# A change to a kernel

A Trainium2 kernel in raw Bass. Each change is traced through the code before it is run; then its result is given, and at the end why.

## The inputs

From the reference program:

~~~python
D_MODEL = 1024
BATCH = 1
SEQ = 256
DEPTH = 1
HEAD_DIM = 128
HEADS_PER_GROUP = 4
DILATED_GROUPS = ((128, 1), (512, 4), (2048, 16))
N_GROUPS = 3
N_ATTN_HEADS = N_GROUPS * HEADS_PER_GROUP
ATTN_QKV_WIDTH = N_ATTN_HEADS * HEAD_DIM
ATTN_OUT_WIDTH = HEADS_PER_GROUP * HEAD_DIM
BAND_BLOCK = 128
LRU_WIDTH = D_MODEL
LRU_HEADS = 4
LRU_HEAD_DIM = LRU_WIDTH // LRU_HEADS
CONV_WIDTH = 4
LRU_C = 8.0
D_FF = 2816
REL_BUCKETS = 32
REL_MAX_DISTANCE = 2048
NORM_EPS = 1e-6
N_BRANCHES = 2
W_IN_COLS = 3 * ATTN_QKV_WIDTH + 2 * LRU_WIDTH + N_BRANCHES * D_MODEL
GRID_W = 64
CTX_LEN = 256
MIX_WIDTH = D_MODEL
RWKV_WIDTH = MIX_WIDTH // 2
HEAD_SIZE = 64
RWKV_HEADS = RWKV_WIDTH // HEAD_SIZE
FNET_WIDTH = MIX_WIDTH - RWKV_WIDTH
FNET_GROUPS = 8
FNET_GROUP_W = FNET_WIDTH // FNET_GROUPS
DECAY_LORA = 64
ICLR_LORA = 64
GATE_LORA = 128
N_DIR = 2
SHIFT_WIDTH = 3 * RWKV_WIDTH + N_DIR * (DECAY_LORA + ICLR_LORA + GATE_LORA)
IN_WIDTH = SHIFT_WIDTH + FNET_WIDTH
TOP_K = 4
def setup_inputs(seed=0):
    out = dict(first_inputs(seed))
    for name, value in second_inputs(seed + 1).items():
        if name != "x":
            out[name + "_2"] = value
    return out
def setup_inputs(seed=0):
    import zlib
    import numpy as np
    out = dict(_drawn_inputs(seed))
    spreads = {}
    factors = {'lru_b_x': 8.0,
     'lru_b_a': 8.0,
     'ffn2_norm_post': 3.153,
     'b_ada_2': 3.713,
     'w2_decay_2': 8.0,
     'a0_2': 3.046,
     'a2_iclr_2': 3.723,
     'r_k_2': 6.254,
     'k_k_2': 3.706,
     'k_a_2': 3.397,
     'gn_g_2': 8.0,
     'gn_b_2': 32.005,
     'b_fno_2': 26.88,
     'b_router_2': 26.603,
     'b1_2': 27.597,
     'b2_2': 8.0,
     'ln2_b_2': 2.806,
     'ln1_b_2': 2.717}
    for name, (base, spread) in spreads.items():
        noise = np.random.default_rng([zlib.crc32(name.encode()), seed]).standard_normal(out[name].shape)
        drawn = base * np.exp(spread * noise) if base else spread * noise
        out[name] = __import__('jax').numpy.asarray(drawn.astype(out[name].dtype))
    for name, factor in factors.items():
        out[name] = (out[name] * factor).astype(out[name].dtype)
    return out
~~~

## The kernel

This version passes the check below. Parts that the changes do not touch are left out, as marked.

~~~python
import math
from contextlib import ExitStack
import concourse.bass as bass
from concourse import mybir
import numpy as np
F32 = mybir.dt.float32
I32 = mybir.dt.int32
U32 = mybir.dt.uint32
ALU = mybir.AluOpType
ACT = mybir.ActivationFunctionType
AX = mybir.AxisListType.X
P = 128
D = 1024
KD = D // P
S = 256
# ... lines 16 to 32 left out
BS = 128
# ... lines 34 to 101 left out
def shape_constants():
# ... lines 103 to 107 left out
    cols["ident"] = np.eye(P)
# ... lines 109 to 111 left out
        before = (r < c) if d == 0 else (r > c)
# ... lines 113 to 117 left out
        before = (ic < jc) if d == 0 else (ic > jc)
        cols[f"pair{d}"] = np.concatenate([before, before | (ic == jc)], 1)
        after = (ic > jc) if d == 0 else (ic < jc)
# ... lines 121 to 132 left out
    for tt in range(TT):
# ... lines 134 to 137 left out
    cols["slots"] = np.tile(1 + np.arange(3 * BS)[None], (P, 1))
# ... lines 139 to 147 left out
    for n, a in cols.items():
        names[n] = (at, a.shape[1])
        at += a.shape[1]
# ... lines 151 to 167 left out
NCONST = CONST_BLOB.shape[1]
# ... lines 169 to 209 left out
def build(nc, x, out):
    with ExitStack() as ctx:
# ... lines 212 to 229 left out
        def sb(name, shape, dt=F32):
            return ctx.enter_context(nc.sbuf_tensor(name, shape, dt))
# ... lines 232 to 238 left out
        ps = ctx.enter_context(nc.psum_tensor("ps", [P, 8, 512], F32))
        shear = nc.dram_tensor("shear", [NHD, P, EXT], F32, kind="Internal")
        def k_(name, lo=0, n=None, rows=P):
            pos, w = CONST_AT[name]
            return const[0:rows, pos + lo:pos + lo + (w if n is None else n)]
        ident = k_("ident")
        def col(name, i=0, n=1):
            return cols[:, COL_AT[name] + i:COL_AT[name] + i + n]
        def area(base, sizes, start=0, limit=None):
            res, pos = [], start
            for shape in sizes:
                n = int(np.prod(shape[1:]))
                v = base[0:shape[0], pos:pos + n]
                if len(shape) == 3:
                    v = v.rearrange("p (a b) -> p a b", b=shape[2])
                elif len(shape) == 4:
                    v = v.rearrange("p (a b c) -> p a b c", b=shape[2], c=shape[3])
# ... lines 256 to 369 left out
        def root_ahead_act(a):
            a.activation(stat[:, 63:64], k_("ident", 0, 1), ACT.Sqrt)
# ... lines 372 to 392 left out
        def pre_scale_dve(d, tag, tt):
# ... lines 394 to 397 left out
            d.tensor_scalar(diag[:, tt, :], ident, r, None, ALU.mult).then_inc(*up("diag"))
# ... lines 399 to 574 left out
        def setup_pe(pe):
            pe.wait_ge(*at("row0_in", 16))
            pe.wait_ge(*at("const_in", 16))
            pe.transpose(ps[:, 7, 0:8], rows[0:8, 0, :], k_("ident", 0, 8, 8)).then_inc(*up("cols_tp"))
        def setup_end_pe(pe):
            pe.wait_ge(*at("rows_in_a", 16 * (ROWS_ACT - 1)))
            pe.wait_ge(*at("rows_in_p", 16 * (len(COLUMN_ROWS) - ROWS_ACT)))
            pe.transpose(ps[:, 2, 0:ROWS_A], rows[0:ROWS_A, 0, :], k_("ident", 0, ROWS_A, ROWS_A))
            pe.transpose(ps[:, 2, P:P + ROWS_B], rows[0:ROWS_B, 1, :], k_("ident", 0, ROWS_B, ROWS_B)).then_inc(*up("cols_tp"))
# ... lines 584 to 664 left out
        def attn_pe(pe):
# ... lines 666 to 669 left out
            for i in range(HG + 1):
# ... lines 671 to 681 left out
                if i:
                    j = i - 1
                    for qt in range(TT):
# ... lines 685 to 687 left out
                        for b in range(3 * (qt + 1)):
                            ins = pe.transpose(banks(3 + qt, 1 + qt)[:, b * P:(b + 1) * P],
                                                   prob[:, j % 2, SPAN[qt][0] + b * P:SPAN[qt][0] + (b + 1) * P], ident)
# ... lines 691 to 998 left out
        def ada_pe(pe, i):
# ... lines 1000 to 1004 left out
            for c in range(3):
                t = 3 * i + c
                for m in ada_both(i):
                    ins = pe.matmul(ps[:, 2, 2 * t + m:2 * t + m + 1], ada_sum[:, i % 2, m, c * P:(c + 1) * P], k_("ones", 0, 1), start=True, stop=True)
            ins.then_inc(*up("w_used"))
        def ctx_pe(pe, q):
# ... lines 1011 to 1013 left out
            for a in range(2):
                for tt in range(TT):
                    ins = pe.transpose(ps[:, 3, a * S + tt * P:a * S + (tt + 1) * P], ctxt[:, tt, (2 * q + a) * P:(2 * q + a + 1) * P], ident)
# ... lines 1017 to 1064 left out
        def gate_rows_pe(pe):
            pe.wait_ge(*at("modT", 2))
            for i, t in enumerate((16, 40)):
                ins = pe.transpose(ps[0:KD, 2, i * P:(i + 1) * P], modT[:, t:t + KD, 0], ident)
# ... lines 1069 to 1120 left out
        def in2_pe(pe):
            for b in range(4):
                tt, k0 = b // 2, 4 * (b % 2)
                pe.wait_ge(*at("lat_x", tt + 1))
                for k in range(4):
                    ins = pe.transpose(ps[:, b, k * P:(k + 1) * P], h[:, tt, (k0 + k) * P:(k0 + k + 1) * P], ident)
# ... lines 1127 to 1151 left out
        def in2_shift_act(a):
            a.wait_ge(*at("cmu", 3))
            for t in IN2:
                i = t[1]
                if i == 18:
                    a.activation(stat[:, 63:64], k_("ident", 0, 1), ACT.Tanh)
# ... lines 1158 to 1215 left out
        def spectrum_pe(pe):
            pe.wait_ge(*at("p_read", 20))
            for i in range(8):
# ... lines 1219 to 1221 left out
                pe.matmul(ps[:, 4 + i % 4, 0:2 * P], fT[:, f, tt * P:(tt + 1) * P], k_("dft_c"), start=True, stop=True).then_inc(*up("xcs_mm"))
        def positions_pe(pe):
            pe.wait_ge(*at("xcs", 8))
            for f in range(4):
                for tt in range(TT):
                    for part, name in ((0, f"dft_t{tt}"), (1, f"dft_s{tt}")):
                        ins = pe.matmul(ps[:, 4 + f, 0:S], XCS[:, tt, f, part * P:(part + 1) * P], k_(name),
# ... lines 1229 to 1247 left out
        VISITS = []
# ... lines 1249 to 1258 left out
        id64 = k_("ident64")
# ... lines 1260 to 1275 left out
        def evacuated(e, sec, g):
            groups = GROUPS[sec][:g + 1]
            if groups[-1][1] == 1:
                e.wait_ge(*at("tok_k", TOK_K[sec] + sum(what == 1 for _, what in groups)))
            else:
                e.wait_ge(*at("tok_a", TOK_A[sec] + sum(what != 1 for _, what in groups)))
        def section_pe(pe, sec):
# ... lines 1283 to 1285 left out
            for g, (i, what) in enumerate(GROUPS[sec]):
# ... lines 1287 to 1289 left out
                if what == "g":
                    _, dr, tl = VISITS[4 + i]
                    pe.wait_ge(*at("gate_lora", 1))
                    ins = pe.matmul(o, pT[:, 14 + dr, S + tl * P:S + (tl + 1) * P], g2g[:, dr, :], start=True, stop=True)
                else:
                    c0 = sec * S + i * P
                    for t in range(4):
                        ins = pe.transpose(o[:, t * P:(t + 1) * P], pT[:, 4 * what + t, c0:c0 + P], ident)
# ... lines 1298 to 1350 left out
        def sums_pe(pe, v):
# ... lines 1352 to 1356 left out
            for b, name in ((2, "exc"), (3, "inc")):
                pe.matmul(ps[:, b, :], k_(f"cum_{name}{dr}"), sgm, start=True, stop=True).then_inc(*up("cums"))
        def sums_end_pe(pe, v):
# ... lines 1360 to 1362 left out
            pe.matmul(ps[:, 0, :], k_(f"cum_rem{dr}"), sgm, start=True, stop=True).then_inc(*up("cums"))
            for q in range(HP):
                ins = pe.matmul(ps[:, 1, 2 * q:2 * q + 2], sgm[:, q * P:(q + 1) * P], k_("chunks"), start=True, stop=True)
            ins.then_inc(*up("cums"))
        def turn_pe(pe, v, names):
            row = {"A": (2, AXs[v % 2][:, 0, :], "A"), "B": (3, Bt, "R" if lat(v) else "K"), "K": (0, Kt, "P"), "R": (1, Rt, "C")}
            for name in names:
# ... lines 1370 to 1372 left out
                for q in range(HP):
                    ins = pe.transpose(ps[:, b, q * P:(q + 1) * P], src[:, q * P:(q + 1) * P], ident)
# ... lines 1375 to 1399 left out
        def known_pe(pe, v):
            sec, _, tl = VISITS[v]
# ... lines 1402 to 1450 left out
        def gains_pe(pe, v):
            sec, _, tl = VISITS[v]
# ... lines 1453 to 1475 left out
        def within_pe(pe, v):
            sec, _, tl = VISITS[v]
# ... lines 1478 to 1601 left out
        def sums_act(a, v):
            dr, q = VISITS[v][1], v % 2
            a.wait_ge(*at("cums", 4 * v + 1))
            a.activation(AXs[q][:, 0, :], ps[:, 2, :], ACT.Exp, bias=k_(f"base{dr}", 0, 1)).then_inc(*up("ex"))
            a.wait_ge(*at("cums", 4 * v + 2))
            a.activation(Kt, ps[:, 3, :], ACT.Exp, bias=k_(f"base{dr}", 2, 1), scale=-1.0).then_inc(*up("ex"))
        def sums_end_act(a, v):
            dr, q = VISITS[v][1], v % 2
            if lat(v):
                a.activation(Rt, ps[:, 3, :], ACT.Exp, bias=k_(f"base{dr}", 1, 1)).then_inc(*up("ex"))
            a.wait_ge(*at("cums", 4 * v + 3))
            a.activation(BK[q][:, 1, :], ps[:, 0, :], ACT.Exp, bias=k_(f"base{dr}", 3, 1)).then_inc(*up("ex"))
            a.wait_ge(*at("cums", 4 * v + 4))
            a.activation(pcs[q], ps[:, 1, 0:2 * HP].rearrange("p (q c) -> p q c", c=2), ACT.Exp, bias=k_("base_all")).then_inc(*up("ex"))
# ... lines 1616 to 1694 left out
        def rwkv_pool(p):
            for v in range(NV):
                p.wait_ge(*at("Mb", 2 * v + 2))
                for l in range(NL):
# ... lines 1699 to 1701 left out
                    p.tensor_tensor(ME[:, (n % 2) * RH:(n % 2 + 1) * RH, :], MbT[v % 2][:, 0, :, :],
                                    k_(f"lev{LEVELS[l]}").unsqueeze(1).to_broadcast([P, RH, HN]), ALU.mult).then_inc(*up("ME"))
# ... lines 1704 to 1738 left out
        def masks_dve(d, v):
            sec, dr, tl = VISITS[v]
            q, wd = v % 2, 2 if lat(v) else 1
            pair = k_(f"pair{dr}").rearrange("p (a n) -> p a n", n=HN)[:, 0:wd, :].unsqueeze(2).to_broadcast([P, wd, HP, HN])
# ... lines 1743 to 1750 left out
            d.tensor_tensor(TI[q][:, 0, :, :].rearrange("p (b q) n -> p b q n", b=2), halves(2, 0).rearrange("p b (q n) -> p b q n", n=HN),
                            k_(f"first{dr}").unsqueeze(1).unsqueeze(1).to_broadcast([P, 2, HP, HN]), ALU.mult).then_inc(*up("dve_own"))
            d.wait_ge(*now("Mb"))
            d.tensor_tensor(TI[q][:, 1, :, :], MbT[q][:, 0, :, :], k_("lev1").unsqueeze(1).to_broadcast(every), ALU.mult).then_inc(*up("dve_own"))
# ... lines 1755 to 1874 left out
            rows_dve(d, 0)
            masks_dve(d, 0)
            decay_dve(d, 1)
            remaining_dve(d, 0)
            for v in range(NV + 1):
                this, before, after = v < NV, v > 0, v + 1 < NV
                out_ = before and lat(v - 1)
                if not before:
                    section_dve(d, 1)
                if this:
                    level_dve(d, v, 0)
                if v == NV:
                    output_dve(d, v - 2)
                if before:
                    decayed_dve(d, v - 1)
                    local_dve(d, v - 1)
                if v == NV:
                    output_ahead_dve(d, v - 1)
                elif before and v - 2 >= 4:
                    output_dve(d, v - 2)
                if v == 1:
                    unit_keys_dve(d, 1, 0)
                if v == 2:
                    unit_keys_dve(d, 1, 1)
                if v == 3:
                    unit_keys_end_dve(d, 1)
                if this:
                    level_dve(d, v, 1)
                if after:
                    rates_dve(d, v + 1)
                if this:
                    if lat(v):
                        bonus_dve(d, v)
                    level_dve(d, v, 2)
                if out_:
                    centre_dve(d, v - 1)
                if after:
                    rows_dve(d, v + 1)
                if this:
                    level_dve(d, v, 3)
                if after and lat(v + 1):
                    read_row_dve(d, v + 1)
                if out_:
                    spread_dve(d, v - 1)
                if this:
                    if lat(v):
                        bonus_end_dve(d, v)
                    level_dve(d, v, 4)
                if after:
                    masks_dve(d, v + 1)
                if v + 2 < NV:
                    decay_dve(d, v + 2)
                if after:
                    remaining_dve(d, v + 1)
                if out_ and v < NV:
                    norm_dve(d, v - 1)
            output_last_dve(d, NV - 1)
        def load_moe(e):
            def get(dst, src, name="moe_const"):
                e.dma_start(dst, src).then_inc(sems(name), 16)
            def out2(lo, hi):
                get(ringf[:, lo[0]:lo[1]].rearrange("p (k n) -> p k n", n=D),
                    x["w_out_2"][0, hi[0] * P:hi[1] * P, :].rearrange("(k p) n -> p k n", p=P), "out2_in")
            e.wait_ge(*at("S", 8))
            out2((0, 2 * D), (0, 2))
            e.wait_ge(*at("rows_out", 32))
            e.wait_ge(*at("al_sum", NV))
            for i in range(2):
                get(rowb[:, i, :], rows_dram.ap()[i].partition_broadcast(P), f"gate_in{i}")
            get(wr, x["w_router_2"][0].rearrange("(k p) n -> p k n", p=P))
            get(brb, x["b_router_2"][0].partition_broadcast(P))
            get(b2s, x["b2_2"][0])
            for q in range(4):
                get(b1q[q * NE:(q + 1) * NE, :], x["b1_2"][0, :, q * 512:(q + 1) * 512])
            get(ln1g, x["ln1_g_2"][0].partition_broadcast(P))
            get(ln1b, x["ln1_b_2"][0].partition_broadcast(P))
            e.wait_ge(*at("y", 3))
            out2((5120, 5120 + 6 * D), (2, KD))
        def load_last(p):
            p.wait_ge(*at("acc0", 2))
# ... lines 1955 to 1960 stand in the diff
            fourier_out_pe(pe, 0, (4, 5, 6, 7))
            for tt in (1, 0):
                pe.wait_ge(*at("v_end", 3 if tt else 4))
                if tt:
                    pe.wait_ge(*at("F", 2 * NV))
                else:
                    pe.wait_ge(*at("S", 2 * NV - 1))
                for t in range(4):
                    ins = tr(ps[:, 3 - tt, t * P:(t + 1) * P], rw[:, tt, t * P:(t + 1) * P], ident)
                ins.then_inc(*up(f"rw_tp{tt}"))
                pe.wait_ge(*at("catT", 2 - tt))
                for nh in range(2):
                    for k in range(4):
                        ins = out2_pe(pe, tt, k, nh)
                    ins.then_inc(*up(f"out2_{tt}"))
            pe.wait_ge(*at("moe_const", MOE_CONST))
            for tt in (1, 0):
                pe.wait_ge(*at("xhat", 2 - tt))
                for kh in range(2):
                    for k in range(4 * kh, 4 * kh + 4):
                        ins = tr(ps[:, 2 * (1 - tt) + kh, k % 4 * P:(k % 4 + 1) * P], h[:, tt, k * P:(k + 1) * P], ident)
                    ins.then_inc(*up(f"h2_tp{tt}"))
                if tt:
                    fold_pairs_pe(pe)
                for k in range(KD):
                    if tt:
                        pe.wait_ge(*at("h2T1", k + 1))
# ... lines 1988 to 1995 stand in the diff
            mm(ps[:, 4, NE:2 * NE], k_("earlier"), mask[:, 1, :], start=False, stop=True).then_inc(*up("ranks_mm"))
            mm(ps[:, 5, 0:NE], k_("ones"), mask[:, 0, :], start=True, stop=False)
            mm(ps[:, 5, 0:NE], k_("ones"), mask[:, 1, :], start=False, stop=True)
            pe.wait_ge(*at("sel0", 1))
            gather_pe(pe)
            pe.wait_ge(*at("mask4", 1))
            for tt in range(TT):
                ins = mm(ps[:, 5, NE:NE + 1], mask4[:, tt, :], k_("ones", 0, 1), start=(tt == 0), stop=(tt == 1))
            ins.then_inc(*up("totals_mm"))
            pe.wait_ge(*at("perm", 1))
            mm(ps[0:1, 4, 0:NE], k_("expert", 0, 1, NE), perm[0:NE, :], start=True, stop=True)
            mm(ps[0:1, 4, NE:2 * NE], ccol[0:NE, :], perm[0:NE, :], start=True, stop=True).then_inc(*up("ids_mm"))
            pe.wait_ge(*at("gw", 1))
            for tt in range(TT):
                tr(ps[0:NE, 5, tt * P:(tt + 1) * P], gw[:, tt, :], ident)
            for tt in range(TT):
                ins = tr(ps[0:NE, 5, S + tt * P:S + (tt + 1) * P], rk[:, tt, :], ident)
            ins.then_inc(*up("turned"))
        def sorted_pe(pe):
            mm = pe.matmul
            pe.wait_ge(*at("cnt", 1))
            pe.wait_ge(*at("rkT", 1))
            for tt in range(TT):
                mm(ps[:, 4, tt * NE:(tt + 1) * NE], rkT[:, tt * P:(tt + 1) * P], perm[0:NE, :], start=True, stop=True)
                ins = mm(ps[:, 4, (2 + tt) * NE:(3 + tt) * NE], GT[:, tt * P:(tt + 1) * P], perm[0:NE, :], start=True, stop=True)
            ins.then_inc(*up("sorted_mm"))
        def folded_act(a, dst, src, k, fold_=fold1):
            return a.activation(dst, src, ACT.Identity, bias=fold_[:, 1, k:k + 1], scale=fold_[:, 0, k:k + 1])
        def folded_dve(d, dst, src, k, fold_=fold1):
            return d.tensor_scalar(dst, src, fold_[:, 0, k:k + 1], fold_[:, 1, k:k + 1], ALU.mult, ALU.add)
        def fold_pairs_pe(pe):
            for j in range(2):
                to = ps[:, 6, 0:16].rearrange("p (i c j) -> p i c j", c=4, j=2)[:, :, :, j]
                for part in range(2):
                    rows_ = slice(part * HALF, (part + 1) * HALF)
                    ins = pe.matmul(to[rows_], ident[:, j:P:2], fold1[:, :, part:KD:2], start=True, stop=True)
            ins.then_inc(*up("fold_mm"))
        def mid_act(a):
            act = a.activation
            for tt in (1, 0):
                a.wait_ge(*at(f"rw_tp{tt}", 1))
                act(catT[:, 0:4, tt * P:(tt + 1) * P], ps[:, 3 - tt, :].rearrange("p (a b) -> p a b", b=P), ACT.Copy).then_inc(*up("catT"))
            a.wait_ge(*at("fold1", 1))
            for tt in (1, 0):
                if tt == 0:
                    a.wait_ge(*at("fold_mm", 1))
                    act(fold_pairs.rearrange("p a b -> p (a b)"), ps[:, 6, 0:16], ACT.Copy).then_inc(*up("fold_pairs"))
                a.wait_ge(*at("ln_var", 2 - tt))
                act(stat[:, 30 + tt:31 + tt], stat[:, 28 + tt:29 + tt], ACT.Sqrt).then_inc(*up("ln_root"))
                for k in range(8 if tt else 4):
                    if k % 4 == 0:
                        a.wait_ge(*at(f"h2_tp{tt}", k // 4 + 1))
                    folded_act(a, h2T[:, k, tt * P:(tt + 1) * P], ps[:, 2 * (1 - tt) + k // 4, k % 4 * P:(k % 4 + 1) * P], k).then_inc(*up(f"h2T{tt}"))
            a.wait_ge(*at("top", 1))
            for tt in range(TT):
                act(ek[:, tt, :], ek[:, tt, :], ACT.Exp).then_inc(*up("ek"))
            a.wait_ge(*at("mask", 1))
            act(mask4.rearrange("p t (r e) -> p t r e", e=NE), mask.unsqueeze(2).to_broadcast([P, TT, 4, NE]), ACT.Copy).then_inc(*up("mask4"))
        def residual_dve(d, tt):
            stt, c = d.scalar_tensor_tensor, 12 * tt
            part, mv = stat[:, c:c + 12], stat[:, 24 + 2 * tt:26 + 2 * tt]
            d.wait_ge(*at(f"gate_in0", 16))
            for nh in range(2):
                d.wait_ge(*at(f"out2_{tt}", nh + 1))
                d.tensor_tensor(gated2[:, half(nh)], ps[:, 4 + 2 * tt + nh, :], rowb[:, 0, half(nh)], ALU.mult).then_inc(*up("dve_own"))
                d.wait_ge(*now("dve_own"))
                stt(h[:, tt, half(nh)], h[:, tt, half(nh)], DEEP, gated2[:, half(nh)], ALU.mult, ALU.add).then_inc(*up("dve_own"))
                d.wait_ge(*now("dve_own"))
                d.bn_stats(part[:, 6 * nh:6 * nh + 6], h[:, tt, half(nh)]).then_inc(*up("dve_own"))
            d.wait_ge(*now("dve_own"))
            d.bn_aggr(mv, part).then_inc(*up("dve_own"))
            d.wait_ge(*now("dve_own"))
            d.tensor_scalar_add(stat[:, 28 + tt:29 + tt], mv[:, 1:2], LN_EPS).then_inc(*up("ln_var"))
        def normed_dve(d, tt):
            r = stat[:, 30 + tt:31 + tt]
            d.wait_ge(*at("ln_root", 2 - tt))
            d.reciprocal(r, r).then_inc(*up("dve_own"))
            d.wait_ge(*now("dve_own"))
            d.tensor_scalar(h[:, tt, :], h[:, tt, :], stat[:, 24 + 2 * tt:25 + 2 * tt], r, ALU.subtract, ALU.mult).then_inc(*up("xhat"))
        def mid_dve(d):
# ... lines 2076 to 2084 left out
            count = k_("count")
# ... lines 2086 to 2122 left out
            stt(keys, ps[:, 5, 0:NE], float(NE), k_("key_row"), ALU.mult, ALU.add).then_inc(*up("dve_own"))
            d.tensor_copy(ccol, ps[:, 5, NE:NE + 1]).then_inc(*up("dve_own"))
            d.wait_ge(*now("dve_own"))
            stt(rank, ccol, float(NE), k_("key_col"), ALU.mult, ALU.add).then_inc(*up("dve_own"))
# ... lines 2127 to 2137 left out
            tt_(keys[0:1, :], ps[0:1, 4, NE:2 * NE], k_("room", 0, NE, 1), ALU.add).then_inc(*up("dve_own"))
# ... lines 2139 to 2234 left out
        def select_tp_pe(pe):
            for tt in range(TT):
                ins = pe.transpose(ps[:, 4, tt * P:(tt + 1) * P], selg[:, tt, :], ident)
# ... lines 2238 to 2262 left out
        def act_tp_pe(pe):
            for j in range(KD):
                ins = pe.transpose(banks(6, 2)[:, j * P:(j + 1) * P], act_[:, j // 2 * 2 * P + j % 2:(j // 2 + 1) * 2 * P:2], ident)
# ... lines 2266 to 2387 left out
        def moe_act(a, turns):
            act = a.activation
            xs_bank = banks(6, 2).rearrange("p (k n) -> p k n", k=KD)
            def fetch(to):
                act(selT[:, to, :], ps[:, 4, 0:S], ACT.Copy).then_inc(sems("selT"), 1)
# ... lines 2393 to 2430 left out
        def select(d, s, ranks, gates_, part):
# ... lines 2432 to 2434 left out
            shape = [P, TT, w, n]
            to = (sel, selg)[part].rearrange("p t (a n) -> p t a n", a=w)
            if part == 0:
                return d.tensor_tensor(to, k_("slots", 0, n).unsqueeze(1).unsqueeze(1).to_broadcast(shape),
                                       ranks[:, :, lo:hi].unsqueeze(3).to_broadcast(shape), ALU.is_equal)
            return d.tensor_tensor(to, sel.rearrange("p t (a n) -> p t a n", a=w), gates_[:, :, lo:hi].unsqueeze(3).to_broadcast(shape), ALU.mult)
# ... lines 2441 to 2444 left out
        def moe_dve(d, turns):
# ... lines 2446 to 2469 left out
            for s in range(NBLK + 1):
# ... lines 2471 to 2473 left out
                if s:
                    if s == NBLK:
                        most = most_tokens(d)
                        tt_(rks[:, :, :], rks[:, :, :], k_("room").unsqueeze(1).to_broadcast([P, TT, NE]), ALU.add).then_inc(sems("shifted"), 1)
# ... lines 2478 to 2502 left out
            def more(i, b, n):
# ... lines 2504 to 2507 left out
                at_ = const[:, bass.ds(b * BS + CONST_AT["slots"][0], BS)]
# ... lines 2509 to 2568 left out
        def load_rows(e, which, name_in):
            for name, n in which:
                at_ = COL_AT[name]
                src = x[name]
                if len(src.shape) == 3:
                    src = src.rearrange("a b c -> (a b c)")
                elif len(src.shape) == 2:
# ... lines 2576 to 2578 left out
        def _(e):
# ... lines 2580 to 2592 left out
        def _(a):
            a.dma_start(ident, x["const"][:, 0:P]).then_inc(sems("const_in"), 16)
# ... lines 2595 to 2620 left out
        def _(d):
# ... lines 2622 to 2638 left out
        def _(p):
# ... lines 2640 to 2654 left out
        def _(pe):
# ... lines 2656 to 2677 left out
def kernel(**inputs):
# ... lines 2679 to 2682 left out
    arrays.update(const=CONST_BLOB, hot=BIAS_HOT, mask=BIAS_MASK)
    given = {name: nc.dram_tensor("in_" + name, a.shape, mybir.dt.from_np(a.dtype), kind="ExternalInput").ap()
# ... lines 2685 to 2689 left out
~~~

## The check

Each version is built for the chip and then run in the instruction-level simulator with its race detector on. The run must end, and the outputs must be finite and agree with the reference within bounds. A version can fail by a data race, a semaphore race, a deadlock, NaN or inf, wrong values, a read of memory that it has not written, or a refusal by the build. The simulator fills memory that was never written with NaN and refuses most reads of bytes that still belong to an earlier tile.

## Change 1, to the kernel above

~~~diff
--- before.py
+++ after.py
@@ -1955,6 +1955,10 @@
             p.dma_start(ln2b, x["ln2_b_2"][0].partition_broadcast(P)).then_inc(sems("ln2_in"), 16)
             p.dma_start(ln2g, x["ln2_g_2"][0].partition_broadcast(P)).then_inc(sems("ln2_in"), 16)
         MOE_CONST = 9 * 16
+        def unread_pe(pe, to, times):
+            n = to.shape[1]
+            for _ in range(times):
+                pe.matmul(to, ident, k_("slots", 0, n), start=True, stop=True)
         def mid_pe(pe):
             mm, tr = pe.matmul, pe.transpose
             fourier_out_pe(pe, 1, (7,))
@@ -1988,8 +1992,13 @@
                     else:
                         pe.wait_ge(*(at("h2T0", k + 1) if k < 4 else at("h2T0d", k - 3)))
                     ins = mm(ps[:, 7, tt * NE:(tt + 1) * NE], h2T[:, k, tt * P:(tt + 1) * P], wr[:, k, :], start=(k == 0), stop=(k == KD - 1))
+                    if tt and k < KD - 1:
+                        unread_pe(pe, ps[:, 2, 128:256], 1)
                 ins.then_inc(*up(f"logits{tt}"))
+                if tt:
+                    unread_pe(pe, ps[:, 2, 128:384], 2)
             bias_up_pe(pe, [k_("own", r, 1) for r in BLOCKS[0]])
+            unread_pe(pe, ps[:, 5, 128:384], 5)
             pe.wait_ge(*at("mask", 1))
             mm(ps[:, 4, 0:NE], k_("earlier"), mask[:, 0, :], start=True, stop=True)
             mm(ps[:, 4, NE:2 * NE], k_("ones"), mask[:, 0, :], start=True, stop=False)
~~~

### Trace

1. Hunk by hunk.
 - Hunk 1 adds `unread_pe(pe, to, times)`: a plain PE matmul with stationary `ident` and moving `k_("slots", 0, n)`, `start=True, stop=True`, and no semaphore.
 - Hunk 2a adds one such matmul into `ps[:, 2, 128:256]` after each of k=0..6, only when tt=1.
 - Hunk 2b adds two into `ps[:, 2, 128:384]` after the `logits1` increment.
 - Hunk 2c adds five into `ps[:, 5, 128:384]` after `bias_up_pe` and before the wait on `mask`.

2. Operand shapes. `ps` is [P, 8, 512] and the integer index drops the bank axis, so `to.shape[1]` is 128 or 256. `slots` holds `3 * BS` = 384 columns, so n=256 stays inside. The contraction is 128 by 128 and the output is [128, n] fp32, which spans at most bytes 512 to 1536 of one 2 KiB bank. All operands are fp32, with SBUF in and PSUM out. These are legal.

3. Does the logits increment still sit on the right instruction? `ins` is assigned only by the `mm` into bank 7, since `unread_pe` returns nothing. At k=7 the guard `k < KD - 1` is false. `ins.then_inc(*up(f"logits{tt}"))` therefore lands on the k=7 logits matmul, and no count changes.

4. Does a fresh `start=True` break the open logits group? That group accumulates in `ps[:, 7, tt*NE:...]` from k=0 to k=7. The PSUM page of the Trainium skill limits a clear to the 2 KiB bank written. The added writes go to bank 2, so the bits of bank 7 stand.

5. Who else holds bank 2 while tt=1 runs? Earlier, `tr(ps[:, 3 - tt, ...])` wrote bank 2 for tt=1 and bank 3 for tt=0. ACT reads them in `mid_act` and increments `catT` once each. PE passes `pe.wait_ge(*at("catT", 2 - tt))`, value 1 and then 2, before this loop begins. The bank 2 read has completed at value 1.

6. Trips of the tt=1 loop. The transposes fill banks `2 * (1 - 1) + kh` = 0 and 1, and ACT copies all eight pieces from banks 0 and 1. First trip: wait h2T1 ≥ 1, logits matmul to bank 7, extra to bank 2. Middle trip k=4: wait 5, with the same banks. Last trip k=7: wait 8, logits only, then two extras in bank 2. `fold_pairs_pe` uses bank 6. No printed reader touches bank 2 at this time.

7. Can an extra overwrite the tt=0 transposes, which use banks 2 and 3? Those are issued after the tt=1 pass, on the same engine. The skill states that matmuls start and complete in program order, so they land last. `h2_tp0` rises on a later PE instruction, so the readers of bank 2 wait until the extras are finished. Every write spans all rows, which leaves no row-tile overlap.

8. Bank 5 before the extras: `out2_0` with nh=1 wrote `ps[:, 5, :]`, and `residual_dve` for tt=0 reads it as `4 + 2 * tt + nh` = 5. Is that read finished? Its product increments `dve_own`, and later instructions wait on it before `bn_aggr`, `ln_var` and then `normed_dve`, which raises `xhat` to 2. PE waited `at("xhat", 2)` at the head of tt=0, long before the five extras. That read is ordered.

9. Bank 5 afterwards: `mm(ps[:, 5, 0:NE], ..., start=True)` clears the bits anew and overwrites columns 0 to NE. The next two matmuls close that sum with nothing inserted between them. `mask4` totals also begin with start, and the `turned` transposes overwrite the columns later. The values left in 128:384 have no printed reader before they are replaced.

10. `bias_up_pe` is left out, so its bank and reader are unseen. A result in bank 5 would collide with hunk 2c. No printed line puts it there.

11. Are the `slots` bytes loaded when PE reads them? The array is part of `const`. Only the first P columns are printed as a separate load. The remaining load lines are left out. PE has by then used `dft_t*`, `cum_*`, `chunks` and `own` from the same blob, and `slots` follows `dft_t*`. The printed `more` only forms a view of it. No printed write alters it, so the extra is a read beside reads.

12. Deadlock and values: the extras wait on nothing and signal nothing, so they only delay PE. Their results are finite, 1 to 256 through an identity, and no output takes them in.

13. Weighing: no printed line gives a race or a changed number. The riskiest new access is the five writes into bank 5, closed against the residual read by `pe.wait_ge(*at("xhat", 2 - tt))`. The unseen bank of `bias_up_pe` and the load of `slots` leave some doubt. The forecast is a pass, as filler matmuls that keep the PE busy.

Verdict before the run: it passes the check (chance of passing: 84 in 100).

### Result

The version passed the check. It also gave the right result on a Trainium2 chip.

## Why change 1 passed

A near version failed with a data race:

~~~text
PsumBankConflict: PSUM bank conflict (core 0): Activation READ(ps) and the earlier PE WRITE(ps) both use PSUM bank 6, partitions 0-31, and nothing orders them: the earlier instruction is PE instruction #5473 and engine Activation is only synchronized with PE instructions through #5471.
Prior Instruction I-12877 :  PE Matmult out=[dt.float32@ps_set+3200:[[4096, 128], [1, 128]]] in=[dt.float32@const_set+3275:[[3759, 128], [1, 128]], dt.float32@const_set:[[3759, 128], [1, 128]]] start_tensor_calc=True stop_tensor_calc=True tile_size=(128, 128) tile_position=(0, 0) 
[cut]
~~~

From that version to this one:

~~~diff
--- before.py
+++ after.py
@@ -1994,10 +1994,10 @@
                     ins = mm(ps[:, 7, tt * NE:(tt + 1) * NE], h2T[:, k, tt * P:(tt + 1) * P], wr[:, k, :], start=(k == 0), stop=(k == KD - 1))
                     if tt and k < KD - 1:
-                        unread_pe(pe, ps[:, 6, 128:256], 1)
+                        unread_pe(pe, ps[:, 2, 128:256], 1)
                 ins.then_inc(*up(f"logits{tt}"))
                 if tt:
-                    unread_pe(pe, ps[:, 6, 128:384], 2)
+                    unread_pe(pe, ps[:, 2, 128:384], 2)
             bias_up_pe(pe, [k_("own", r, 1) for r in BLOCKS[0]])
-            unread_pe(pe, ps[:, 6, 128:384], 5)
+            unread_pe(pe, ps[:, 5, 128:384], 5)
             pe.wait_ge(*at("mask", 1))
             mm(ps[:, 4, 0:NE], k_("earlier"), mask[:, 0, :], start=True, stop=True)
~~~

The easiest place to break is the bank that the unread matmuls write, because they carry no semaphore, so another engine is ordered after them only through a later PE increment. In the near version that bank was 6. There `fold_pairs_pe` writes `ps[:, 6, 0:16]` and raises `fold_mm`, and ACT, after `a.wait_ge(*at("fold_mm", 1))`, reads `ps[:, 6, 0:16]` into `fold_pairs`. The wait covers PE only up to the fold matmul, while the unread matmuls into bank 6 follow it. The message says this: ACT is synchronized through PE #5471, the write is #5473. Its output is 128 columns wide, so it is one of the in-loop calls, and the reader is likely the `fold_pairs` copy. Columns 128 onward are disjoint from 0:16, yet the bank is shared; the PSUM page of the Trainium skill makes bank and quadrant the unit of conflict.

In this version the loop writes bank 2. Its last printed reader, the ACT copy of `ps[:, 3 - tt, :]` for tt=1, is closed by `pe.wait_ge(*at("catT", 2 - tt))`. The tt=0 transposes refill the bank later on PE, and their readers wait for `h2_tp0`. Bank 5 was last read, in printed lines, by `residual_dve` for tt=0, closed by `pe.wait_ge(*at("xhat", 2 - tt))` with value 2.

The trace in hindsight. The forecast was right. Steps 5 to 8 decided it: they name the readers of banks 2 and 5 and the waits that close them. Step 12 gives 1 to 256 for the extras as a whole; the calls in the tt=1 loop use n=128, so their values are 1 to 128, and finiteness holds either way. Step 9 is false in two details. The bank 5 sum is closed by one further matmul, the `start=False, stop=True` one, and not by two. The `turned` transposes write only `ps[0:NE, 5, ...]`, and `b1q` puts four groups of NE rows on the partitions, so NE is at most 32; the fillers' values in the rows from NE up are not replaced by them, and what keeps those values harmless is that no printed line reads them. Step 11's "`slots` follows `dft_t*`" rests on left-out lines, and `own` is read only after the fillers of the loop. Step 6 notes `fold_pairs_pe` in bank 6 but not the ACT read there, which is likely what the near version hit. Steps 10 and 11 rested on left-out lines, the bank of `bias_up_pe` and the load of `slots`; the simulator pass shows no conflict or unwritten read from either.

To carry over. When filler matmuls without a semaphore are added, list for the whole PSUM bank, not only the columns written, the last reader on another engine, and check that PE has waited for that reader before the first filler.
